# A change to a kernel

A Trainium2 kernel in raw Bass. Each change is traced through the code before it is run; then its result is given, and at the end why.

## The inputs

From the reference program:

~~~python
D_MODEL = 1024
BATCH = 1
SEQ = 256
DEPTH = 2
CHUNK = 64
N_A_LAYERS = DEPTH // 2
N_B_LAYERS = DEPTH - N_A_LAYERS
EPS = 1e-6
MA_HEADS = 8
MA_QK = 64
MA_V = D_MODEL // MA_HEADS
MA_CONV = 4
MA_QK_COLS = 2 * MA_HEADS * MA_QK
MA_PROJ = MA_QK_COLS + 2 * D_MODEL + 2 * MA_HEADS
SB_HEADS = 16
SB_DIM = D_MODEL // SB_HEADS
SB_BLOCK = 128
PEER_HEADS = 8
PEER_NKEYS = 128
PEER_EXPERTS = PEER_NKEYS * PEER_NKEYS
PEER_QDIM = 256
PEER_TOPK = 16
PEER_BLOCK = 128
N_EVEN = (DEPTH + 1) // 2
N_ODD = DEPTH // 2
DIFF_HEADS = 4
DIFF_QK_DIM = 64
DIFF_V_DIM = 2 * DIFF_QK_DIM
ATTN_Q_BLOCK = 128
MOBA_HEADS = 4
MOBA_HEAD_DIM = 128
MOBA_BLOCK = 256
MOBA_TOPK = 3
MOBA_Q_CHUNK = 64
DIFF_QK_W = DIFF_HEADS * 2 * DIFF_QK_DIM
DIFF_V_W = DIFF_HEADS * DIFF_V_DIM
MOBA_W = MOBA_HEADS * MOBA_HEAD_DIM
HY_IN_W = 2 * DIFF_QK_W + DIFF_V_W + 3 * MOBA_W
HY_MIX_W = DIFF_V_W + MOBA_W
GLA_HEADS = 4
GLA_K_W = D_MODEL // 2
GLA_V_W = D_MODEL
GLA_DK = GLA_K_W // GLA_HEADS
LN_EPS = 1e-5
def setup_inputs(seed=0):
    out = dict(first_inputs(seed))
    for name, value in second_inputs(seed + 1).items():
        if name != "x":
            out[name + "_2"] = value
    return out
def setup_inputs(seed=0):
    import zlib
    import numpy as np
    out = dict(_drawn_inputs(seed))
    spreads = {}
    factors = {'ada_b': 3.009,
     'norm_mix_g': 5.918,
     'norm_ffn_g': 4.028,
     'ma_hnorm_g': 7.322,
     'kv_ada_b': 8.0,
     'kv_norm_g': 7.892,
     'k_norm_g': 8.0,
     'sb_q_norm_g': 8.0,
     'diff_lambda_2': 2.998,
     'diff_subln_2': 30.19,
     'gla_b_gate_2': 8.0,
     'gla_norm_2': 26.594}
    for name, (base, spread) in spreads.items():
        noise = np.random.default_rng([zlib.crc32(name.encode()), seed]).standard_normal(out[name].shape)
        drawn = base * np.exp(spread * noise) if base else spread * noise
        out[name] = jnp.asarray(drawn.astype(out[name].dtype))
    for name, factor in factors.items():
        out[name] = (out[name] * factor).astype(out[name].dtype)
    return out
~~~

## The kernel

This version passes the check below. Parts that the changes do not touch are left out, as marked.

~~~python
import math
import numpy as np
import concourse.bass as bass
from concourse import mybir
from concourse.alu_op_type import AluOpType as ALU
from contextlib import ExitStack
D = 1024
T = 256
TB = T // 128
RING = 4
SPLITS = 4
EPS = 1e-6
# ... lines 13 to 24 left out
FIRST = {}
# ... lines 26 to 32 left out
ADA_ROWS = len(ADA_POS) // 8
TAIL = 3
SPLIT_TURNS = (0, 1, 2, 4, 5, 6, 7, 8)
NORMS = {"mix0": (0, 0, 1), "ffn0": (1, 3, 4), "kv": (2, 8, 9), "mix1": (3, 6, 7), "ffn1": (4, 11, 12)}
LN_TURNS = {6: 0, 7: 1, 8: 2}
# ... lines 38 to 57 left out
def build(nc, io, out):
# ... lines 59 to 66 left out
    with ctx:
# ... lines 68 to 76 left out
        hTsplit = sbuf("hT_split", [128, 2, 8, T], fp32r)
# ... lines 78 to 80 left out
        mods = sbuf("mods", [128, ADA_ROWS, 8])
        gains = sbuf("gains", [128, len(NORMS), 8])
        silu_row = sbuf("silu_c_row", [128, D])
        ln_cols = sbuf("ln_columns", [128, 2 * len(LN_TURNS), 8])
# ... lines 85 to 88 left out
        ps = ctx.enter_context(nc.psum_tensor("ps", [128, 8, 512], fp32))
# ... lines 90 to 93 left out
        normed_low = arena[:, 0:2 * D].rearrange("p (c t) -> p c t", t=T)
        normed_tok = arena[:, 3 * D:5 * D].rearrange("p (c t) -> p c t", t=T)
        HIGH, REST = 0, 1
# ... lines 97 to 119 left out
        after_dve = Chain(dve, "dve_step_done")
# ... lines 121 to 134 left out
        scale_ready = sem("scale_ready")
# ... lines 136 to 150 left out
        turned = sem("turned")
        turned_out = sem("turned_out")
# ... lines 153 to 166 left out
        def passes(out_, stationary, moving, start, stop):
            order = ((HIGH, HIGH), (HIGH, REST), (REST, HIGH))
# ... lines 169 to 172 left out
        def wide_passes(bank, stationary, moving, start, stop):
            pe.matmul(ps[:, bank, :].rearrange("p (k t) -> p k t", k=2), stationary(HIGH), moving, start=start, stop=stop, skip_group_check=True)
            return pe.matmul(ps[:, bank, 0:T], stationary(REST), moving[:, HIGH, :], start=False, stop=stop, skip_group_check=True)
# ... lines 176 to 181 left out
        def high(n, i=0, step=1):
# ... lines 183 to 186 left out
            act.activation(wsplit[:, n % SPLITS, HIGH, :], ring[:, slot(POS[n]), :], ACT.Copy).then_inc(high_ready, 1)
# ... lines 188 to 190 left out
        def rest(eng, n, i=0, step=1):
            eng.wait_ge(high_ready, i * step + (n + 1))
            w = wsplit[:, n % SPLITS]
            eng.tensor_tensor(w[:, REST, :], ring[:, slot(POS[n]), :], w[:, HIGH, :].bitcast(fp32), ALU.subtract).then_inc(split_ready, 1)
# ... lines 195 to 199 left out
        def chunk_split(turn, c):
            for m, (first, _) in enumerate(CHUNK_GROUPS):
                if turn is not None and c == first:
# ... lines 203 to 205 left out
        def outs_before(turn):
            return sum(OUT_GROUPS[:turn])
# ... lines 208 to 218 left out
        def lin_rows(n0, bank, turn=None, tail=False, split=None, split0=0, between=None, bank_free=None, rows_of=lambda part, c: hTsplit[:, part, c, :]):
            def tile(c, tb, halves=(0, 1)):
# ... lines 221 to 223 left out
                for b in range(TB) if tb is None else (tb,):
                    if c == 0 and b == 1 and bank_free is not None:
# ... lines 226 to 231 left out
            for c in range(8 - TAIL if tail else 8):
                chunk_split(turn, c)
                if split is not None:
                    pe.wait_ge(split, split0 + c + 1)
                tile(c, None).then_inc(tiles_used, 1)
                if between is not None:
                    between(c)
            def piece(n, tb, lo, hi):
                c = 8 - TAIL + n
                if tb == 0 and lo == 0:
                    if split is not None:
# ... lines 243 to 256 left out
        def lin_cols(n, dst, i=0, step=1, turn=None, moving=hTsplit):
            pe.wait_ge(split_ready, i * step + (n + 1))
            w = wsplit[:, n % SPLITS]
            for c in range(8):
                chunk_split(turn, c)
                mm = passes(dst, lambda part: w[:, part, c * 128:(c + 1) * 128], lambda part: moving[:, part, c, :], c == 0, c == 7)
            mm.then_inc(tiles_used, 1)
        def first_two_cols(n, dst, second, turn):
            w, w2 = wsplit[:, n % SPLITS], wsplit[:, (n + 1) % SPLITS]
            pe.wait_ge(split_ready, n + 1)
            for c in range(8):
                chunk_split(turn, c)
                at = slice(c * 128, (c + 1) * 128)
                mm = passes(dst, lambda part: w[:, part, at], lambda part: hTsplit[:, part, c, :], c == 0, c == 7)
# ... lines 271 to 274 left out
                for part in (HIGH, REST):
                    pe.matmul(second, w2[:, HIGH, at], hTsplit[:, part, c, :], start=c == 0 and part == HIGH, stop=False, skip_group_check=True)
            pe.wait_ge(split_ready, n + 2)
            for c in range(8):
                mm = pe.matmul(second, w2[:, REST, c * 128:(c + 1) * 128], hTsplit[:, HIGH, c, :], start=False, stop=c == 7, skip_group_check=True)
            mm.then_inc(tiles_used, 1)
        def first_two_wide(n, bank, bank2, turn):
            w, w2 = wsplit[:, n % SPLITS], wsplit[:, (n + 1) % SPLITS]
            pe.wait_ge(split_ready, n + 1)
            for c in range(8):
                chunk_split(turn, c)
                at = slice(c * 128, (c + 1) * 128)
                mm = wide_passes(bank, lambda part: w[:, part, at], hTsplit[:, :, c, :], c == 0, c == 7)
# ... lines 288 to 291 left out
                pe.matmul(ps[:, bank2, :].rearrange("p (k t) -> p k t", k=2), w2[:, HIGH, at], hTsplit[:, :, c, :], start=c == 0, stop=False, skip_group_check=True)
            pe.wait_ge(split_ready, n + 2)
            for c in range(8):
                mm = pe.matmul(ps[:, bank2, 0:T], w2[:, REST, c * 128:(c + 1) * 128], hTsplit[:, HIGH, c, :], start=False, stop=c == 7, skip_group_check=True)
# ... lines 296 to 298 left out
        def gate_w_act(src):
            act.activation(gate_w(HIGH), src, ACT.Copy).then_inc(gate_w_high, 1)
        def gate_w_dve(n, src):
            dve.wait_ge(gate_w_high, n + 1)
            dve.tensor_tensor(gate_w(REST), src, gate_w(HIGH).bitcast(fp32), ALU.subtract).then_inc(gate_w_ready, 1)
# ... lines 304 to 324 left out
        def turn_pe(n, src=tok):
            ahead, ahead_bank, behind, bank = HOLDS.get(n, (0,) * 4)
            hold_pe(ahead, ahead_bank)
            for k, (tb, c0, c1) in enumerate(((0, 0, 4), (0, 4, 8), (1, 0, 2), (1, 2, 4), (1, 4, 6), (1, 6, 8))):
                written = turn_waits(n)[k]
                if written is not None:
                    pe.wait_ge(*written)
                if k == 0 and n >= 1:
                    pe.wait_ge(turned_out, outs_before(n))
                for c in range(c0, c1):
                    mm = pe.transpose(turned_chunk(c)[:, tb * 128:(tb + 1) * 128], src[:, tb, c * 128:(c + 1) * 128], ident[:])
                if tb:
                    mm.then_inc(turned, 1)
            hold_pe(behind, bank)
        def turned_group(c0, c1):
            b, at = 4 + c0 // 2, T * (c0 % 2)
            return ps[:, b, at:at + T * (c1 - c0)].rearrange("p (c t) -> p c t", t=T)
        def turned_chunk(c):
            return ps[:, 4 + c // 2, T * (c % 2):T * (c % 2) + T]
        def turn_act(n):
            for c0, c1 in CHUNK_GROUPS:
                act.wait_ge(turned, 4 * n + c0 // 2 + 1)
                act.activation(hTsplit[:, HIGH, c0:c1], turned_group(c0, c1), ACT.Copy).then_inc(turned_out, 1)
        def turn_rest_dve(n):
            for m, (c0, c1) in enumerate(CHUNK_GROUPS):
                high, low = (hTsplit[:, k, c0:c1] for k in (HIGH, REST))
                dve.wait_ge(turned_out, outs_before(n) + (2 if m < 2 else m + 1))
                dve.tensor_tensor(low, turned_group(c0, c1), high.bitcast(fp32), ALU.subtract).then_inc(x_split_ready, 1)
        def affine_turn_act(n, scale, bias, normed):
            for c in range(8):
                if c % 2 == 0:
                    act.wait_ge(turned, 4 * n + c // 2 + 1)
                step = act.activation(normed[:, c], turned_chunk(c), ACT.Identity, scale=scale[:, c:c + 1], bias=bias[:, c:c + 1])
                if c == 0 or c % 2:
                    step.then_inc(turned_out, 1)
        def modulated_turn_act(n, norm, scaled, normed=normed_low):
            k, shift, _ = NORMS[norm]
            act.wait_ge(scale_ready, scaled)
            affine_turn_act(n, gains[:, k], mods[:, shift], normed)
        def norm_turn_dve(n, normed):
            for m, (c0, c1) in enumerate(CHUNK_GROUPS):
                high, low = (hTsplit[:, k, c0:c1] for k in (HIGH, REST))
                dve.wait_ge(turned_out, outs_before(n) + m + 1)
                after_dve(dve.tensor_copy(high, normed[:, c0:c1]))
                dve.tensor_tensor(low, normed[:, c0:c1], high.bitcast(fp32), ALU.subtract).then_inc(x_split_ready, 1)
        ss = stat[:, 10:14]
        rms_eps, ln_eps, second_bias = stat[:, 81:82], stat[:, 82:83], stat[:, 83:84]
        std = stat[:, 4:6]
        rstd = stat[:, 6:8]
        def sqrt_table_act():
            act.activation(stat[:, 8:9], ident[:, 0:1], ACT.Sqrt)
        def squares_count(k):
            return 4 * k - 2 if k else 0
        def rms_act(k, n0=None):
            def square(tb, at, columns):
                act.activation(tok[:, tb, columns], x[:, tb, columns], ACT.Square, accum_out=ss[:, at:at + 1]).then_inc(squares_ready, 1)
            def root(tb, squares, at, bias):
                act.wait_ge(squares_ready, squares_count(k) + squares)
                act.activation(std[:, tb:tb + 1], ss[:, at:at + 1], ACT.Sqrt, scale=1.0 / D, bias=bias).then_inc(rms_std, 1)
            sqrt_table_act()
            if k == 0:
                act.wait_ge(ones_set, 3)
# ... lines 387 to 414 left out
        def residual_dve(k, gate_k, gate, done_tiles, n0, rms=None, bank=0, scale=1.0):
            def gated(tb, columns):
                y = ps[:, bank + 2 * tb:bank + 2 * tb + 2, :].rearrange("p a b -> p (a b)")
                after_dve(dve.scalar_tensor_tensor(out=tok[:, tb, columns], in0=y[:, columns], scalar=scale, in1=gate[:, columns], op0=ALU.mult, op1=ALU.mult))
# ... lines 419 to 433 left out
            if rms is not None:
# ... lines 435 to 440 left out
            if rms is not None:
# ... lines 442 to 447 left out
        def ln_act(k, n0=None, turn=None, normed=None, beside=None):
            def root(tb):
                act.wait_ge(ln_var, 2 * k + tb + 1)
                act.activation(std[:, tb:tb + 1], agg[:, tb, 1:2], ACT.Sqrt, bias=ln_eps).then_inc(ln_std, 1)
            sqrt_table_act()
            if turn is None:
# ... lines 454 to 456 left out
            r = LN_TURNS[turn]
# ... lines 458 to 460 left out
            if beside is not None:
# ... lines 462 to 464 left out
            affine_turn_act(turn, ln_cols[:, 2 * r], ln_cols[:, 2 * r + 1], normed)
# ... lines 466 to 468 left out
        def ln_sum_dve(tb, columns, bank=0):
# ... lines 470 to 475 left out
        def ln_part_dve(tb, half, bank=0):
# ... lines 477 to 484 left out
        def layer_norm_dve(k, done_tiles, n0, bank=0):
# ... lines 486 to 504 left out
        def affine_steps_dve(k, turn):
            def times(tb):
                if tb == 0:
                    dve.wait_ge(turned, 4 * turn + 4)
# ... lines 509 to 515 left out
        def last_norm_dve(k, done_tiles):
# ... lines 517 to 519 left out
            def scaled(tb, columns):
# ... lines 521 to 536 left out
            scaled(0, slice(0, D)).then_inc(x_half, 1)
# ... lines 538 to 541 left out
            scaled(1, slice(0, 512)).then_inc(x_ready, 1)
            scaled(1, slice(512, D)).then_inc(x_ready, 1)
# ... lines 544 to 558 left out
        def ada_dve(a, products):
# ... lines 560 to 564 left out
            if c == 7:
                dve.wait_ge(ada_used, a + 1)
                dve.tensor_tensor(mods[:, row, :], mods[:, row, :], dots[:, row % 2], ALU.add).then_inc(mod_ready, 1)
# ... lines 568 to 572 left out
        def first_mod_out_dve(bank):
            dve.wait_ge(mod_summed, 1)
            dve.tensor_tensor(mods[:, 0, :], mods[:, 0, :], ps[:, bank, 0:8], ALU.add).then_inc(mod_ready, 1)
# ... lines 576 to 584 left out
        def scale_dve(norm):
            k, _, scale = NORMS[norm]
            dve.wait_ge(mod_ready, scale + 1)
            dve.scalar_tensor_tensor(out=gains[:, k, :], in0=mods[:, scale, :], scalar=1.0, in1=gains[:, k, :], op0=ALU.add,
                                     op1=ALU.mult).then_inc(scale_ready, 1)
        gate_rows = nc.dram_tensor("gate_rows", (3 * D,), fp32).ap()
        def gate_row_out_sp(k):
            row = GATE_ROW[k]
            sp.wait_ge(mod_ready, row + 1)
            sp.dma_start(gate_rows[(k - 1) * D:k * D].rearrange("(c p) -> p c", p=128), mods[:, row, :], allow_slow_non_contiguous=True).then_inc(gate_spread, 16)
# ... lines 595 to 606 left out
        def gate_spread_pe(k, bank):
            row = GATE_ROW[k]
            pe.wait_ge(mod_ready, row + 1)
            for c in range(8):
                mm = pe.matmul(ps[:, bank + c // 4, (c % 4) * 128:(c % 4 + 1) * 128], mods[:, row, c:c + 1].broadcast_to([128, 128]), ident[:],
# ... lines 612 to 624 left out
        def dense_pe(n0, n, jbefore, turn_n):
            def up(j, p, i, wait, turn=None):
# ... lines 627 to 630 left out
                for c in range(8):
                    chunk_split(turn, c)
                    if j == n - 1:
                        mm = passes(first_of(up_bank(j)), lambda part: w[:, part, c * 128:(c + 1) * 128], lambda part: hTsplit[:, part, c, :], c == 0, c == 7)
                    else:
                        mm = wide_passes(up_bank(j), lambda part: w[:, part, c * 128:(c + 1) * 128], hTsplit[:, :, c, :], c == 0, c == 7)
# ... lines 637 to 667 left out
        def dense_act(n0, n, jbefore, pbefore):
# ... lines 669 to 678 left out
            def hidden_top(j, i, wait):
# ... lines 680 to 682 left out
                act.activation(hidden[:, j % 3, HIGH, :], activated[:, j % 3, :], ACT.Copy).then_inc(hidden_high, 1)
# ... lines 684 to 704 left out
        def dense_dve(n0, n, jbefore, pbefore, beside):
# ... lines 706 to 715 left out
            def hidden_rest(j, i):
                dve.wait_ge(hidden_high, i * PAIRS + (jbefore + j + 1))
                dve.tensor_tensor(hidden[:, j % 3, REST, :], activated[:, j % 3, :], hidden[:, j % 3, HIGH, :].bitcast(fp32),
# ... lines 719 to 727 left out
            for k in range(PAIRS):
                step(k + 2, (2 * k + 5, 2 * k + 6), 0)
                if beside[k] is not None:
# ... lines 731 to 769 left out
        ml_sc, ml_arg_r, ml_e_r, ml_p_r, ml_pv, ml_den_d, ml_th_r, ml_sq_r, ml_ss, ml_t1_r, ml_var_r, ml_std_r, ml_r_r, ml_spread, ml_x_r, ml_xh, ml_out = (
# ... lines 771 to 774 left out
        ML_T = FIRST["mlstm"]
        ML_O = FIRST["mlstm_out"]
# ... lines 777 to 781 left out
        def mlstm_pool():
# ... lines 783 to 788 left out
            rests_pool(ML_T + 1, 3)
            pool.wait_ge(ml_gate_dve, M_READY)
            pool.dma_start(ml_rows.rearrange("(h t) -> h t", t=T), ml_M).then_inc(ml_M_moved, 16)
            for n in range(ML_T + 4, ML_T + 6):
# ... lines 793 to 795 left out
            for n in range(ML_T + 6, ML_T + 10):
                rest(pool, n)
        def mlstm_pe():
# ... lines 799 to 806 left out
            for c in range(8):
                chunk_split(0, c)
                at = GATE_COLS * (c % 4)
                mm = passes(ps[0:GATE_COLS, 2, 0:T], lambda part: ml_gate_w(part)[:, c // 4, at:at + GATE_COLS], lambda part: hTsplit[:, part, c, :],
                            c == 0, c == 7)
            mm.then_inc(ml_gates, 1)
            for c in range(8):
# ... lines 814 to 817 left out
                lin_cols(ML_T + c, ps[:, QK_BANK[c], 0:T])
# ... lines 819 to 835 left out
            lin_rows(ML_T + 8, 0, between=beside_v)
            pe.wait_ge(ml_cols_ready, 1)
            def values(h):
                pe.wait_ge(ml_p_r, h + 1)
                if h >= 2:
                    pe.wait_ge(ml_t1_r, h - 1)
                p, v, o, sums = ml_p[:, h % 2], ml_v[:, :, 128 * h:128 * h + 128], ps[:, h % 2, :], ps[0:8, 2 + h // 4, :]
                pe.matmul(o[:, 0:T], v[:, 0], p[:, 0:T], start=True, stop=False, skip_group_check=True)
                pe.matmul(o[:, 128:T], v[:, 1], p[:, T:384], start=False, stop=True, skip_group_check=True).then_inc(ml_pv, 1)
                pe.matmul(sums[:, 0:T], ml_pick[:, h, :], p[:, 0:T], start=h % 4 == 0, stop=False, skip_group_check=True)
                pe.matmul(sums[:, 128:T], ml_pick[:, h, :], p[:, T:384], start=False, stop=h % 4 == 3, skip_group_check=True).then_inc(ml_den_d, 1)
            def squares(h):
                pe.wait_ge(ml_sq_r, h + 1)
                pe.matmul(ps[0:8, 2 + h // 4, T:2 * T], ml_pick[:, h, :], ml_sq[:, h % 2], start=False, stop=h % 4 == 3,
                          skip_group_check=True).then_inc(ml_ss, 1)
            def spread(h):
                pe.wait_ge(ml_r_r, h // 4 + 1)
                if h in (2, 6):
                    pe.wait_ge(ml_x_r, h if h == 2 else 4)
                pe.matmul(ps[:, 3 if h in (4, 5) else 2, T * (h % 2):T * (h % 2) + T], ml_sel[:, h, :], ml_r[:, h // 4, :], start=True, stop=True).then_inc(ml_spread, 1)
            for h in range(8):
                if h >= 2:
                    pe.wait_ge(ml_th_r, h - 1)
                lin_cols(ML_T + 16 + h, ps[:, 6 + h % 2, 0:T])
                if h == 0:
                    pe.wait_ge(ml_v_r, 2)
                if h == 7:
                    spread(0)
                    spread(1)
                values(h)
                if h < 6:
                    scores(h + 2)
                if h:
                    squares(h - 1)
            spread(2)
            spread(3)
            squares(7)
            pe.wait_ge(ml_p_r, 8)
            pe.wait_ge(ml_th_r, 8)
            def beside_out(c):
                if c == 2:
                    pe.wait_ge(ml_t1_r, 8)
# ... lines 878 to 881 left out
            lin_rows(ML_O, 4, None, True, split=ml_out, between=beside_out, rows_of=mlstm_out)
        def mlstm_out(part, c):
            return hidden[:, c, part, :] if c < 3 else hTsplit[:, part, c, :]
        def mlstm_act():
# ... lines 886 to 888 left out
            act.activation(ml_gate_w(HIGH), ml_gate_src(), ACT.Copy).then_inc(gate_w_high, 1)
            modulated_turn_act(0, "mix0", 1)
            highs_act(ML_T, 3)
            act.wait_ge(ml_gate_dve, F_ABS)
            act.activation(ml_lnf, ml_lnf, ACT.Exp, scale=-1.0).then_inc(ml_gate_act, 1)
            act.wait_ge(ml_gate_act, F_EXP)
            act.activation(ml_lnf, ml_lnf, ACT.Ln, bias=1.0).then_inc(ml_gate_act, 1)
            def tap(c):
                act.wait_ge(tiles_used, ML_T + c + 1)
                act.activation(ml_y[:, c % 2, :], ps[:, QK_BANK[c], 0:T], ACT.Copy, scale=ml_conv_w[:, c, 3:4]).then_inc(ml_tap, 1)
# ... lines 899 to 910 left out
            high(ML_T + 3)
            for c in range(8):
                if c < 7:
# ... lines 914 to 916 left out
                    high(ML_T + c + 4)
                silu(c)
            highs_act(ML_T + 11, 2)
# ... lines 920 to 922 left out
            def decay(h):
# ... lines 924 to 926 left out
                for at, src, lo, tb in ((0, ml_arg, 0, 0), (128, ml_Mb, 128, 0), (T, ml_arg, 128, 1)):
                    step = act.activation(ml_e[:, h % 2, at:at + 128], src[:, h, lo:lo + 128], ACT.Exp, scale=-1.0, bias=ml_cols[:, tb, h:h + 1])
                step.then_inc(ml_e_r, 1)
            def out_high(h):
                act.wait_ge(ml_x_r, h + 1)
                if h == 3:
                    act.wait_ge(tiles_used, ML_T + 24)
                act.activation(mlstm_out(HIGH, h), ml_x[:, h % 2], ACT.Copy).then_inc(ml_xh, 1)
# ... lines 935 to 941 left out
            highs_act(ML_T + 13, 2)
            act.wait_ge(ml_gate_dve, M_SUM)
            act.activation(ml_nm, ml_sum, ACT.Exp, scale=-1.0).then_inc(ml_gate_act, 1)
            decay(0)
            highs_act(ML_T + 15, 2)
            decay(1)
            act.wait_ge(tiles_used, ML_T + 16)
            for tb in range(TB):
                act.activation(ml_v[:, tb], ps[:, 2 * tb:2 * tb + 2, :].rearrange("p a b -> p (a b)"), ACT.Copy).then_inc(ml_v_r, 1)
            highs_act(ML_T + 17, 2)
            for h in range(8):
                act.wait_ge(tiles_used, ML_T + 16 + h + 1)
                if h >= 2:
                    act.wait_ge(ml_t1_r, h - 1)
                act.activation(ml_th[:, h % 2], ps[:, 6 + h % 2, 0:T], ACT.Tanh, scale=0.5).then_inc(ml_th_r, 1)
# ... lines 957 to 965 left out
                if h < 5:
                    high(ML_T + 19 + h)
# ... lines 968 to 971 left out
                elif h == 6:
                    high(ML_O)
                    high(ML_O + 1)
            high(ML_O + 2)
# ... lines 976 to 978 left out
            high(ML_O + 3)
            std(1)
            for h in range(4, 8):
                high(ML_O + h)
                out_high(h)
            gate_act(0, 0, ml_gate)
        def mlstm_dve():
            dve.wait_ge(silu_c_ready, 1)
            for a in range(16):
                if a == 8:
                    dve.wait_ge(silu_row_ready, 1)
                if a < 8:
                    ada_first_dve(a, ml_acc[:, 0])
                else:
                    ada_dve(a, ml_acc[:, 1])
                if a == 3:
                    rms_rstd_dve(0, 0)
                    rms_tok_dve(0, slice(0, D))
                elif a == 8:
                    rms_rstd_dve(0, 1)
                    rms_tok_dve(1, slice(0, 512))
                    rms_tok_dve(1, slice(512, D))
                elif a == 9:
                    dve.wait_ge(mods_in, 16 * 3)
                    dve.wait_ge(ml_par, 16 * 7)
                    dve.wait_ge(gate_w_high, 1)
                    dve.tensor_tensor(ml_gate_w(REST), ml_gate_src(), ml_gate_w(HIGH).bitcast(fp32), ALU.subtract).then_inc(gate_w_ready, 1)
                    first_mod_out_dve(0)
            scale_dve("mix0")
            norm_turn_dve(0, normed_low)
            rest(dve, ML_T)
            dve.wait_ge(ml_gates, 1)
            dve.wait_ge(ml_ones_set, 3)
            after_dve(dve.tensor_scalar(ml_i, ps[0:8, 2, 0:T], ml_bif[:, 0:1], None, ALU.add))
            after_dve(dve.tensor_scalar(ml_f, ps[FORGET_AT:GATE_COLS, 2, 0:T], ml_bif[:, 1:2], None, ALU.add))
            dve.scalar_tensor_tensor(out=ml_lnf, in0=ml_f, scalar=-1.0, in1=ml_f, op0=ALU.mult, op1=ALU.max).then_inc(ml_gate_dve, 1)
            after_dve(dve.tensor_scalar(ml_hnorm, ml_hnorm, 0.5, None, ALU.mult))
            dve.wait_ge(ml_gate_act, F_LN)
            after_dve(dve.scalar_tensor_tensor(out=ml_f, in0=ml_f, scalar=0.0, in1=ml_lnf, op0=ALU.min, op1=ALU.subtract))
            after_dve(dve.tensor_tensor_scan(ml_F, ml_one, ml_f, 0.0, ALU.mult, ALU.add))
            after_dve(dve.tensor_tensor(ml_u, ml_i, ml_F, ALU.subtract))
            dve.tensor_tensor_scan(ml_M, ml_zero, ml_u, 0.0, ALU.add, ALU.max).then_inc(ml_gate_dve, 1)
            dve.wait_ge(ml_gate_dve, M_READY)
            dve.tensor_tensor(ml_sum, ml_F, ml_M, ALU.add).then_inc(ml_gate_dve, 1)
            for c in range(8):
                dve.wait_ge(ml_tap, c + 1)
                y, raw = ml_y[:, c % 2, :], ps[:, QK_BANK[c], 0:T]
                for tap in range(1, 4):
# ... lines 1027 to 1032 left out
            splits_until(dve, ML_T + 10)
            rest(dve, ML_T + 10)
# ... lines 1035 to 1044 left out
            def gated(h):
                dve.wait_ge(ml_sq_r, h + 1)
                dve.wait_ge(ml_th_r, h + 1)
# ... lines 1048 to 1065 left out
            def out_rest(h):
                dve.wait_ge(ml_xh, h + 1)
                dve.tensor_tensor(mlstm_out(REST, h), ml_x[:, h % 2], mlstm_out(HIGH, h).bitcast(fp32), ALU.subtract).then_inc(ml_out, 1)
            def two_out(h):
                out(h)
                out(h + 1)
                out_rest(h)
                out_rest(h + 1)
            ada_dve(18, ml_acc[:, 1])
            for c in range(3, 8):
                rest(dve, ML_T + 8 + c)
                ada_dve(16 + c, ml_acc[:, 1])
            weigh(0)
            rest(dve, ML_T + 16)
            for a in (24, 25):
                ada_dve(a, ml_acc[:, 1])
            rest(dve, ML_T + 17)
            for h in range(8):
                if h < 6:
                    for a in (26 + 2 * h, 27 + 2 * h):
                        ada_dve(a, ml_acc[:, 1])
                if h < 7:
                    weigh(h + 1)
                if h == 5:
                    variance(0)
                if h == 6:
                    gated(6)
                    ada_dve(38, ml_acc[:, 1])
                    rest(dve, ML_O)
                    two_out(0)
                else:
                    rest(dve, ML_T + 18 + h)
                    gated(h)
                if h == 5:
                    rstd(0)
            two_out(2)
            rest(dve, ML_O + 2)
            variance(1)
            rest(dve, ML_O + 3)
            rstd(1)
            rest(dve, ML_O + 4)
            two_out(4)
            ada_dve(39, ml_acc[:, 1])
            rest(dve, ML_O + 5)
            two_out(6)
            rest(dve, ML_O + 6)
            scale_dve("ffn0")
            rest(dve, ML_O + 7)
            residual_dve(0, 0, ml_gate, ML_O + 8, FIRST["peer0q"], 1, bank=4)
        pr = Place(start=EARLY * T, end=ROUTE)
        pr_sk, pr_iota32 = pr(2, 128), pr(128)
# ... lines 1117 to 1174 left out
        def peer_pe(l, turn):
# ... lines 1176 to 1188 left out
            for s in range(2, 16):
                pe.wait_ge(pr_q_out, 16 * l + s - 1)
                lin_cols(tq + s, ps[:, s % 2, 0:T])
                score(s - 1)
            def up(j):
# ... lines 1194 to 1197 left out
                if wide(j):
                    pe.wait_ge(split_ready, tu + j + 1)
                    w = wsplit[:, (tu + j) % SPLITS]
                    for c in range(8):
                        mm = wide_passes(4 + j % 3, lambda part: w[:, part, c * 128:(c + 1) * 128], hTsplit[:, :, c, :], c == 0, c == 7)
                    mm.then_inc(tiles_used, 1)
                else:
                    lin_cols(tu + j, ps[:, 4 + j % 3, 0:T])
# ... lines 1206 to 1259 left out
        def peer_act(l, turn, norm, scaled):
            tq, tu, td = FIRST[f"peer{l}q"], FIRST[f"up{l}"], FIRST[f"down{l}"]
            rms_act(2 * l + 1, tq)
            modulated_turn_act(turn, norm, scaled)
# ... lines 1264 to 1277 left out
            def next_high(j):
                if not added(j + 3):
                    high(tu + j + 3)
                if added(j + 4):
# ... lines 1282 to 1284 left out
                    act.activation(wsplit[:, n % SPLITS, REST, :], ring[:, slot(POS[n]), :], ACT.Copy, scale=-1.0).then_inc(negated, 1)
# ... lines 1286 to 1307 left out
            def hidden_top(j, i=0):
                if not (isinstance(i, int) and j < 3):
                    act.wait_ge(tiles_used, i * BODY + (td + j - 2))
                act.activation(hidden[:, j % 3, HIGH, :], acts(j, i), ACT.Copy).then_inc(hidden_high, 1)
# ... lines 1312 to 1331 left out
                if j == HEAD + 3:
                    act.wait_ge(pr_cols_t, l + 1)
                    for n in range(2):
                        src = ps[:, 2, T * n:T * n + T].rearrange("p (q a) -> p q a", a=STEP).unsqueeze(3).broadcast_to([128, STEPS, STEP, 2])
                        act.activation(pr_places[:, :, n], src, ACT.Copy).then_inc(pr_cols_out, 1)
            hidden_first(2)
            act.wait_ge(pr_weighted, weighted_count(l, 127))
            looped = 3 * l
            for j in range(3, 3 + (5 - looped) * BODY):
                high(td + j)
                hidden_top(j)
            if looped:
                with act.Fori(5 - looped, 5) as i:
                    for k in range(BODY):
                        high(td + 3 + k, i, BODY)
                        hidden_top(3 + k, i)
            for j in range(3 + 5 * BODY, 128):
                high(td + j)
                hidden_top(j)
        def peer_dve(l, turn):
            tq, tu, td = FIRST[f"peer{l}q"], FIRST[f"up{l}"], FIRST[f"down{l}"]
            norm_turn_dve(turn, normed_low)
            rests_dve(tq)
            dve.wait_ge(pr_par, 32 * (l + 1))
            def both(f):
                after_dve(*[f(tb) for tb in range(TB)])
            def top16(src, spare, val, idx):
                both(lambda tb: dve.max(val(tb)[:, 0:8], src(tb)))
                both(lambda tb: dve.max_index(idx(tb)[:, 0:8], val(tb)[:, 0:8], src(tb)))
                both(lambda tb: dve.match_replace(spare(tb), val(tb)[:, 0:8], src(tb), -3.0e38))
                both(lambda tb: dve.max(val(tb)[:, 8:16], spare(tb)))
                both(lambda tb: dve.max_index(idx(tb)[:, 8:16], val(tb)[:, 8:16], spare(tb)))
            for s in range(16):
                dve.wait_ge(pr_s_out, 16 * l + s + 1)
                top16(lambda tb: pr_s[:, s % 2, tb], lambda tb: pr_s2[:, tb], lambda tb: pr_val[:, tb, s], lambda tb: pr_idx[:, tb, s])
                dve.memset(stat[:, 253:254], 0.0).then_inc(pr_topped, 1)
            after_dve(dve.tensor_copy(pr_iota, pr_iota32), dve.tensor_copy(pr_idxf, pr_idx))
            for tb in range(TB):
                v = pr_val[:, tb].rearrange("p (h a) k -> p h a k", a=2)
                for a0, na, nb, at in BLOCKS:
                    last = dve.tensor_tensor(pr_cand[:, tb, :, at:at + na * nb].rearrange("p h (a b) -> p h a b", b=nb),
# ... lines 1373 to 1450 left out
            def weighted_onehots(q):
                dve.wait_ge(pr_places_r, STEPS * l + q + 1)
                step = dve.tensor_tensor(step_weights_in[:, q % 2].rearrange("p k a (j d) -> p k a j d", d=2),
# ... lines 1454 to 1456 left out
            def down_rest(j, i=0):
# ... lines 1458 to 1462 left out
                dve.tensor_tensor(hidden[:, j % 3, REST, :], acts(j, i), hidden[:, j % 3, HIGH, :].bitcast(fp32), ALU.subtract).then_inc(hidden_ready, 1)
# ... lines 1464 to 1500 left out
            if l == 0:
                for later in ("kv", "mix1", "ffn1"):
                    scale_dve(later)
            residual_dve(2 * l + 1, 3 if l else 1, edge_b, td + 128, HY_T if l else SB_T, None if l else 2, scale=1.0 / PICK_SCALE)
# ... lines 1505 to 1531 left out
        def sb_pe():
# ... lines 1533 to 1546 left out
            for c in range(8):
# ... lines 1548 to 1552 left out
                elif c >= 2:
                    lin_cols(SB_T + c, ps[:, c % 2, 0:T])
# ... lines 1555 to 1559 left out
            for c in range(8):
# ... lines 1561 to 1564 left out
                lin_cols(FIRST["sb_q"] + c, ps[:, c % 2, 0:T], moving=q_input)
# ... lines 1566 to 1625 left out
        def sb_act():
            rms_act(2, SB_T)
            modulated_turn_act(2, "kv", 3)
# ... lines 1629 to 1636 left out
            def k_std(c):
# ... lines 1638 to 1640 left out
                act.activation(k_root(c), ps[:, 2 + c % 2, 0:T], ACT.Sqrt, bias=sb_gg[:, 1:2]).then_inc(sb_std_r, 1)
            def q_in_place(n, v):
                k, shift, _ = NORMS["mix1"]
                return act.activation(v, v, ACT.Identity, scale=gains[:, k, n:n + 1], bias=mods[:, shift, n:n + 1])
            sqrt_table_act()
            act.wait_ge(sb_gg_r, 1)
            for c in range(8):
# ... lines 1648 to 1651 left out
                if c == 0:
                    act.wait_ge(scale_ready, 4)
                    act.wait_ge(turned, 4 * 3 + 2)
                    for n in range(4):
                        step = q_in_place(n, turned_chunk(n))
                        if n % 2:
                            step.then_inc(turned_out, 1)
                elif c == 1:
                    act.wait_ge(turned, 4 * 3 + 4)
                    for n in range(4, 8):
                        step = q_in_place(n, turned_chunk(n))
                        if n % 2:
                            step.then_inc(turned_out, 1)
# ... lines 1665 to 1675 left out
            def rests(h):
# ... lines 1677 to 1679 left out
                for tb in range(TB):
                    lo, hi = (0, 128) if tb == 0 else (128, 384)
                    step = act.activation(sb_f[:, h % 2, lo + tb:hi + tb], ps[:, 3 - h % 2, lo:hi], ACT.Sigmoid, scale=sb_rq[:, 1, 16 * tb + h:16 * tb + h + 1])
# ... lines 1683 to 1688 left out
            def out_high(c):
                act.wait_ge(sb_pv, 2 * c + 2)
                act.activation(hTsplit[:, HIGH, c, :], ps[:, 4 + c % 2, 0:T], ACT.Copy).then_inc(sb_oh, 1)
# ... lines 1692 to 1702 left out
            for h in range(4):
                turned_out_(h)
                rests(h + 2)
                more_high()
            act.wait_ge(tiles_used, FIRST["sb_v"] + 8)
            for odd in range(2):
                step = act.activation(sb_v[:, 0, :, odd, 64 * odd:64 * odd + 64], v_rows(0, odd), ACT.Copy)
            step.then_inc(sb_v_r, 1)
            for h in range(4, 16):
                turned_out_(h)
                if h < 14:
                    rests(h + 2)
                if h >= 6 and h % 2 == 0:
                    out_high(h // 2 - 3)
            for c in range(5, 8):
                out_high(c)
            highs_act(FIRST["sb_out"] + 3, 5)
        def sb_dve():
            norm_turn_dve(2, normed_low)
            rests_dve(SB_T)
            dve.wait_ge(sb_par, 16 * 3)
            after_dve(dve.scalar_tensor_tensor(out=sb_gg[:, 0:1], in0=sb_g[:, 0:1], scalar=-8.0, in1=sb_g[:, 1:2], op0=ALU.mult, op1=ALU.mult))
            dve.memset(sb_gg[:, 1:2], 64 * EPS).then_inc(sb_gg_r, 1)
            def q_split(high, low, src):
                after_dve(dve.tensor_copy(high, src))
                dve.tensor_tensor(low, src, high.bitcast(fp32), ALU.subtract).then_inc(sb_hq, 1)
            for m in range(4):
                dve.wait_ge(turned_out, outs_before(3) + m + 1)
                q_split(q_input[:, HIGH, 2 * m:2 * m + 2], q_input[:, REST, 2 * m:2 * m + 2], turned_group(2 * m, 2 * m + 2))
            for c in range(8):
                dve.wait_ge(sb_std_r, c + 1)
                r = k_root(c)
                after_dve(dve.reciprocal(r, r))
                dve.wait_ge(sb_raw, c + 1)
                for odd in range(2):
                    p = slice(64 * odd, 64 * odd + 64)
                    step = dve.scalar_tensor_tensor(out=sb_keys[p, 2 * c + odd, :], in0=sb_kT[p, c, :], scalar=sb_gg[p, 0:1], in1=r[p], op0=ALU.mult, op1=ALU.mult)
# ... lines 1740 to 1757 left out
            def out_rest(c):
                dve.wait_ge(sb_oh, c + 1)
                dve.tensor_tensor(hTsplit[:, REST, c, :], ps[:, 4 + c % 2, 0:T], hTsplit[:, HIGH, c, :].bitcast(fp32), ALU.subtract).then_inc(sb_or, 1)
# ... lines 1761 to 1811 left out
        def hy_pe():
            turn_pe(5, x)
            def tile(u, a):
                if u:
                    pe.wait_ge(hy_raw, 2 * u + a - 1)
                lin_cols(hy_tile(u) + a, ps[:, channel_bank(u, a), 0:T], turn=None if u or a else 5)
# ... lines 1818 to 1924 left out
        def hy_act():
# ... lines 1926 to 1935 left out
            def soft(u):
                kind, h, n = UNITS[u]
                scale = 64 ** -0.5 if kind == "d" else 128 ** -0.5
                for m in range(n):
# ... lines 1940 to 1943 left out
                    for tb in range(TB):
                        lo, hi = (0, 128) if tb == 0 else (128, 384)
                        act.activation(hy_p[:, b, lo:hi], hy_s[:, b, lo:hi], ACT.Exp, scale=scale, bias=hy_nm[:, b, 2 + tb:3 + tb],
# ... lines 1947 to 1961 left out
            def out_high(u, src):
                if OUT_AT[u] == 3:
                    act.wait_ge(tiles_used, HY_O)
                act.activation(mlstm_out(HIGH, OUT_AT[u]), src, ACT.Copy).then_inc(ml_xh, 1)
# ... lines 1966 to 2010 left out
            ln_act(0, FIRST["mlp0"], 6, normed_tok)
        def hy_dve():
# ... lines 2013 to 2042 left out
            def maxima(u):
                kind, h, n = UNITS[u]
                scale = 64 ** -0.5 if kind == "d" else 128 ** -0.5
                for m in range(n):
# ... lines 2047 to 2052 left out
                    dve.tensor_scalar(hy_nm[:, b, 2:4], hy_nm[:, b, 0:2], -scale, None, ALU.mult).then_inc(hy_nm_r, 1)
# ... lines 2054 to 2072 left out
            def out_rest(u, src):
                i = OUT_AT[u]
                dve.wait_ge(ml_xh, 8 + i + 1)
                dve.tensor_tensor(mlstm_out(REST, i), src, mlstm_out(HIGH, i).bitcast(fp32), ALU.subtract).then_inc(ml_out, 1)
# ... lines 2077 to 2085 left out
            def scaled(j):
# ... lines 2087 to 2124 left out
            scaled(0)
            scaled(1)
# ... lines 2127 to 2134 left out
            scaled(2)
# ... lines 2136 to 2139 left out
            scaled(3)
            out_rest(6, hy_o[:, 3])
            layer_norm_dve(0, HY_T + 32, FIRST["mlp0"], bank=4)
        def ln_pool(k, dst):
            if k:
                pool.wait_ge(x_affine, k)
            else:
                pool.wait_ge(x_ready, 4)
            for r, name in enumerate(("ln_mix_g", "ln_mix_b") if k % 2 == 0 else ("ln_ffn_g", "ln_ffn_b")):
                pool.dma_start(dst[:, r, :], io[name][k // 2, :].partition_broadcast(128)).then_inc(rows_in, 16)
        def mlp_pe(n, turn):
            turn_pe(turn, x)
            dense_pe(FIRST[f"mlp{n}"], 32, 256 + 32 * n, turn)
        def mlp_act(n, turn):
            dense_act(FIRST[f"mlp{n}"], 32, 256 + 32 * n, 32 * n)
            if n:
                ln_act(3)
            else:
                ln_act(1, GL_T, 7, gl_normed, gla_gate_act)
        def mlp_dve(n, turn):
            norm_turn_dve(turn, normed_tok)
            rests_dve(FIRST[f"mlp{n}"])
            times, plus = affine_steps_dve(2 * n, turn)
            dense_dve(FIRST[f"mlp{n}"], 32, 256 + 32 * n, 32 * n,
                      (None, None, lambda: times(0), lambda: plus(0), lambda: times(1), lambda: plus(1)))
            if n:
                last_norm_dve(3, FIRST["mlp1"] + 64)
            else:
                layer_norm_dve(1, FIRST["mlp0"] + 64, GL_T)
        gl = Place(2 * D, EDGE)
        gl_wl, gl_wu, gl_bg = gl(8, 16), gl(512, parts=16), gl(4)
        gl_mask, gl_norm = gl(GLA_LEVELS, 128), gl(2)
        gl_low = gl(T, parts=16)
        gl_q, gl_k, gl_b, gl_one = gl(4, T), gl(4, T), gl(4, T), gl(T)
        gl_qd, gl_kd = gl(GLA_LEVELS, 4 * T), gl(GLA_LEVELS - 1, 4 * T)
        gl_v = gl(TB, D)
        gl_normed = gl_v.rearrange("p a n -> p (a n)").rearrange("p (c t) -> p c t", t=T)
        gl_r = gl(8, T)
        gl_g, gl_l = gl(4, T), gl(4, T)
# ... lines 2179 to 2206 left out
        def gla_pe():
            turn_pe(7, x)
            def gates(c):
                if c == 0:
# ... lines 2211 to 2213 left out
                    for k in range(8):
                        chunk_split(7, k)
                        mm = passes(ps[0:16, 4, 0:T], lambda part: gate_w(part)[:, k, :], lambda part: hTsplit[:, part, k, :], k == 0, k == 7)
# ... lines 2217 to 2224 left out
            for c in range(12):
                if c >= 2:
                    pe.wait_ge(gl_cols, c - 1)
                lin_cols(GL_C + c, ps[:, 4 + c % 2, 0:T])
            def r_tile(k):
# ... lines 2230 to 2233 left out
                lin_cols(GL_R + k, ps[:, 7, 0:T])
# ... lines 2235 to 2319 left out
        def gla_act():
# ... lines 2321 to 2327 left out
            after_act(act.activation(gl_l, gl_l, ACT.Exp, scale=-1.0))
            act.activation(gl_l, gl_l, ACT.Ln, bias=1.0).then_inc(gl_ln, 1)
            highs_act(GL_T + 6, 2)
            def decay(lvl):
                act.wait_ge(gl_dec, lvl + 1)
                if lvl < GLA_LEVELS - 1:
                    first = gla_halves(lvl, gl_kd[:, lvl])[0]
                    act.activation(first, first, ACT.Exp, scale=1.0 / 16)
                second = gla_halves(lvl, gl_qd[:, lvl])[1]
                act.activation(second, second, ACT.Exp, scale=1.0 / 16).then_inc(gl_e, 1)
            def col_out(c):
                act.wait_ge(tiles_used, GL_C + c + 1)
                if c < 4:
                    dst, scale = gl_r[:, c], 1.0
                elif c % 2 == 0:
                    dst, scale = gl_q[:, (c - 4) // 2], 128 ** -0.5
                else:
                    dst, scale = gl_k[:, (c - 4) // 2], 1.0
                act.activation(dst, ps[:, 4 + c % 2, 0:T], ACT.Copy, scale=scale).then_inc(gl_cols, 1)
# ... lines 2347 to 2375 left out
            def out_high(h):
                act.wait_ge(ml_x_r, 12 + h + 1)
                for c in (2 * h, 2 * h + 1):
                    if c == 3:
                        act.wait_ge(tiles_used, GL_O)
                    act.activation(mlstm_out(HIGH, c), gl_r[:, c], ACT.Copy).then_inc(ml_xh, 1)
# ... lines 2382 to 2392 left out
            high(GL_O + 3)
            out_high(0)
            off(3)
            out_high(1)
            square(2)
            high(GL_O + 4)
            root(2, 1)
            square(3)
            out_high(2)
            high(GL_O + 5)
            root(3, 1)
            high(GL_O + 6)
            out_high(3)
            high(GL_O + 7)
            ln_act(2, FIRST["mlp1"], 8, normed_tok)
        def gla_dve():
            dve.wait_ge(gl_par, 16 * 5)
            gate_w_dve(1, gl_wl)
            norm_turn_dve(7, gl_normed)
            rests_dve(GL_T)
            rest(dve, GL_T + 3)
            dve.wait_ge(gl_zeroed, 2 * GLA_LEVELS)
            g, l = gla_flat(gl_g), gla_flat(gl_l)
            for h in range(4):
                dve.wait_ge(gl_gd, h // 2 + 1)
                last = dve.tensor_scalar(gl_g[:, h], ps[:, 6 + h // 2, T * (h % 2):T * (h % 2) + T], gl_bg[:, h:h + 1], None, ALU.add)
            after_dve(last)
            dve.scalar_tensor_tensor(out=l, in0=g, scalar=-1.0, in1=g, op0=ALU.mult, op1=ALU.max).then_inc(gl_abs, 1)
            rest(dve, GL_T + 4)
            rest(dve, GL_T + 5)
            dve.wait_ge(gl_ln, 1)
            after_dve(dve.scalar_tensor_tensor(out=g, in0=g, scalar=0.0, in1=l, op0=ALU.min, op1=ALU.subtract))
            for h in range(4):
                last = dve.tensor_tensor_scan(gl_b[:, h], gl_one, gl_g[:, h], 0.0, ALU.mult, ALU.add)
            after_dve(last)
            def differences(lvl):
                b1, b2 = gla_halves(lvl, gla_flat(gl_b))
# ... lines 2430 to 2522 left out
            def out_rest(h):
                for c in (2 * h, 2 * h + 1):
                    dve.wait_ge(ml_xh, 16 + c + 1)
                    dve.tensor_tensor(mlstm_out(REST, c), gl_r[:, c], mlstm_out(HIGH, c).bitcast(fp32), ALU.subtract).then_inc(ml_out, 1)
# ... lines 2527 to 2602 left out
        def _(eng):
# ... lines 2604 to 2607 left out
            eng.dma_start(mods[:], io["mods"]).then_inc(mods_in, 16)
            eng.dma_start(gains[:], io["gains"]).then_inc(mods_in, 16)
            eng.dma_start(ln_cols[:], io["ln_columns"]).then_inc(mods_in, 16)
# ... lines 2611 to 2635 left out
        def _(eng):
            eng.wait_ge(c_in, 16)
            eng.activation(silu_c, c_col, ACT.Silu).then_inc(silu_c_ready, 1)
            eng.wait_ge(x_in, 16)
            eng.wait_ge(consts_in, 16)
            mlstm_act()
            peer_act(0, 1, "ffn0", 2)
            sb_act()
            peer_act(1, 4, "ffn1", 5)
            hy_act()
            mlp_act(0, 6)
            gla_act()
            mlp_act(1, 8)
        @block.vector
        def _(eng):
            eng.wait_ge(consts_in, 16)
            eng.wait_ge(x_in, 16)
            mlstm_dve()
            peer_dve(0, 1)
            sb_dve()
            peer_dve(1, 4)
            hy_dve()
            mlp_dve(0, 6)
            gla_dve()
            mlp_dve(1, 8)
def row_tiles(w):
    n = w.shape[1] // D
    return w.reshape(8, 128, n, D).transpose(2, 0, 1, 3).reshape(-1, 128, D)
def col_tiles(w):
    n = w.shape[1] // 128
    return w.reshape(8, 128, n, 128).transpose(2, 1, 0, 3).reshape(-1, 128, D)
def dense_tiles(up, down):
    n = up.shape[0]
    tiles = np.empty((2 * n, 128, D), up.dtype)
    tiles[0:2] = up[0:2]
    tiles[2:2 * n - 2:2] = up[2:]
    tiles[3:2 * n - 2:2] = down[:n - 2]
    tiles[2 * n - 2:] = down[n - 2:]
    return tiles
# ... lines 2675 to 2710 left out
def lay_out(a):
# ... lines 2712 to 2734 left out
    io = {
        "stream": stream,
        "mods": columns([*bias0, *bias1[:2], *a["kv_ada_b"].reshape(2, D), *bias1[2:]]),
        "ln_columns": columns([a[f"ln_{kind}_{part}_2"][n] for kind, n in (("mix", 0), ("ffn", 0), ("mix", 1)) for part in "gb"]),
        "gains": columns([a["norm_mix_g"][0], a["norm_ffn_g"][0], a["kv_norm_g"], a["norm_mix_g"][1], a["norm_ffn_g"][1]]),
# ... lines 2740 to 2763 left out
~~~

## The check

Each version is built for the chip and then run in the instruction-level simulator with its race detector on. The run must end, and the outputs must be finite and agree with the reference within bounds. A version can fail by a data race, a semaphore race, a deadlock, NaN or inf, wrong values, a read of memory that it has not written, or a refusal by the build. The simulator fills memory that was never written with NaN and refuses most reads of bytes that still belong to an earlier tile. The race detector takes semaphore waits and drains, with what follows from them, as order. Queue order serves between TensorE's matmuls and transposes, except in the row-tile case below; on another engine it does not order a compute instruction's write after an earlier compute instruction's read, whatever the distance. It also counts as data races, when nothing orders them, two engines on one PSUM bank and 32-partition quadrant, reads included; two matmuls from different row tiles of one tiling mode into one bank and quadrant; and two Pool instructions in which different Q7 cores both read or both write the same 16 partitions, the cores being counted from each operand's start partition. A wait on an engine's compute instruction covers its earlier compute instructions. Most reads of SBUF or PSUM bytes last written under another tensor's name are refused, padding included.

## Change 1, to the kernel above

~~~diff
--- before.py
+++ after.py
@@ -361,11 +361,18 @@
             k, shift, _ = NORMS[norm]
             act.wait_ge(scale_ready, scaled)
             affine_turn_act(n, gains[:, k], mods[:, shift], normed)
-        def norm_turn_dve(n, normed):
+        def norm_turn_dve(n, normed, scale, bias, scaled=None):
             for m, (c0, c1) in enumerate(CHUNK_GROUPS):
                 high, low = (hTsplit[:, k, c0:c1] for k in (HIGH, REST))
-                dve.wait_ge(turned_out, outs_before(n) + m + 1)
-                after_dve(dve.tensor_copy(high, normed[:, c0:c1]))
+                if m == 0:
+                    if scaled is not None:
+                        dve.wait_ge(scale_ready, scaled)
+                    dve.wait_ge(turned, 4 * n + 1)
+                    after_dve(dve.tensor_scalar(hTsplit[:, HIGH, 0], turned_chunk(0), scale[:, 0:1], bias[:, 0:1], ALU.mult, ALU.add))
+                    dve.wait_ge(turned_out, outs_before(n) + 1)
+                else:
+                    dve.wait_ge(turned_out, outs_before(n) + m + 1)
+                    after_dve(dve.tensor_copy(high, normed[:, c0:c1]))
                 dve.tensor_tensor(low, normed[:, c0:c1], high.bitcast(fp32), ALU.subtract).then_inc(x_split_ready, 1)
         ss = stat[:, 10:14]
         rms_eps, ln_eps, second_bias = stat[:, 81:82], stat[:, 82:83], stat[:, 83:84]
@@ -1005,7 +1012,7 @@
                     dve.tensor_tensor(ml_gate_w(REST), ml_gate_src(), ml_gate_w(HIGH).bitcast(fp32), ALU.subtract).then_inc(gate_w_ready, 1)
                     first_mod_out_dve(0)
             scale_dve("mix0")
-            norm_turn_dve(0, normed_low)
+            norm_turn_dve(0, normed_low, gains[:, 0], mods[:, 0], 1)
             rest(dve, ML_T)
             dve.wait_ge(ml_gates, 1)
             dve.wait_ge(ml_ones_set, 3)
@@ -1348,9 +1355,9 @@
             for j in range(3 + 5 * BODY, 128):
                 high(td + j)
                 hidden_top(j)
-        def peer_dve(l, turn):
+        def peer_dve(l, turn, norm, scaled):
             tq, tu, td = FIRST[f"peer{l}q"], FIRST[f"up{l}"], FIRST[f"down{l}"]
-            norm_turn_dve(turn, normed_low)
+            norm_turn_dve(turn, normed_low, gains[:, NORMS[norm][0]], mods[:, NORMS[norm][1]], scaled)
             rests_dve(tq)
             dve.wait_ge(pr_par, 32 * (l + 1))
             def both(f):
@@ -1718,7 +1725,7 @@
                 out_high(c)
             highs_act(FIRST["sb_out"] + 3, 5)
         def sb_dve():
-            norm_turn_dve(2, normed_low)
+            norm_turn_dve(2, normed_low, gains[:, NORMS["kv"][0]], mods[:, NORMS["kv"][1]], 3)
             rests_dve(SB_T)
             dve.wait_ge(sb_par, 16 * 3)
             after_dve(dve.scalar_tensor_tensor(out=sb_gg[:, 0:1], in0=sb_g[:, 0:1], scalar=-8.0, in1=sb_g[:, 1:2], op0=ALU.mult, op1=ALU.mult))
@@ -2157,7 +2164,7 @@
             else:
                 ln_act(1, GL_T, 7, gl_normed, gla_gate_act)
         def mlp_dve(n, turn):
-            norm_turn_dve(turn, normed_tok)
+            norm_turn_dve(turn, normed_tok, ln_cols[:, 2 * LN_TURNS[turn]], ln_cols[:, 2 * LN_TURNS[turn] + 1])
             rests_dve(FIRST[f"mlp{n}"])
             times, plus = affine_steps_dve(2 * n, turn)
             dense_dve(FIRST[f"mlp{n}"], 32, 256 + 32 * n, 32 * n,
@@ -2408,7 +2415,7 @@
         def gla_dve():
             dve.wait_ge(gl_par, 16 * 5)
             gate_w_dve(1, gl_wl)
-            norm_turn_dve(7, gl_normed)
+            norm_turn_dve(7, gl_normed, ln_cols[:, 2 * LN_TURNS[7]], ln_cols[:, 2 * LN_TURNS[7] + 1])
             rests_dve(GL_T)
             rest(dve, GL_T + 3)
             dve.wait_ge(gl_zeroed, 2 * GLA_LEVELS)
@@ -2651,9 +2658,9 @@
             eng.wait_ge(consts_in, 16)
             eng.wait_ge(x_in, 16)
             mlstm_dve()
-            peer_dve(0, 1)
+            peer_dve(0, 1, 'ffn0', 2)
             sb_dve()
-            peer_dve(1, 4)
+            peer_dve(1, 4, 'ffn1', 5)
             hy_dve()
             mlp_dve(0, 6)
             gla_dve()
~~~

### Trace

1. The diff, hunk by hunk.
 - `norm_turn_dve` gains `scale`, `bias`, `scaled`. At m == 0 it waits on `scale_ready` (optional) and `turned` at 4n+1, runs a `tensor_scalar` from `turned_chunk(0)` (PSUM) into `hTsplit[:, HIGH, 0]`, then waits on `turned_out`. The `tensor_copy` stays for other m.
 - `mlstm_dve`: turn 0 with `gains[:, 0]`, `mods[:, 0]`, 1.
 - `peer_dve`: a `norm` and a `scaled` parameter; gains and mods looked up by `NORMS`.
 - `sb_dve`: turn 2, norm "kv", 3.
 - `mlp_dve`: turns 6 and 8, `ln_cols` pairs, no `scaled`.
 - `gla_dve`: turn 7, `ln_cols` pair.
 - The vector block: `peer_dve(0, 1, 'ffn0', 2)` and `peer_dve(1, 4, 'ffn1', 5)`.

2. Which chunks does group m == 0 hold? `CHUNK_GROUPS` is not printed. In `affine_turn_act` the line `if c == 0 or c % 2:` increments `turned_out` at c = 0, 1, 3, 5, 7, five times. The old DVE wait `outs_before(n) + m + 1` before a copy of `normed[:, c0:c1]` fits groups (0,1), (1,2), (2,4), (4,6), (6,8). With (0,2) as first group the wait at +1 would leave chunk 1 uncovered. `turn_rest_dve`, with `2 if m < 2 else m + 1`, agrees. So m == 0 is chunk 0 alone, and writing only `hTsplit[:, HIGH, 0]` covers the whole of `high`.

3. Do the operands carry the same affine? ACT computes `Identity` with scale `gains[:, k]` and bias `mods[:, shift]`. Turn 0: "mix0" is (0, 0, 1), so `gains[:, 0]`, `mods[:, 0]` match. Turn 1: "ffn0" is (1, 3, 4), looked up the same way. Turn 2 uses "kv", k = 2, shift = 8. Turn 4 uses "ffn1", k = 4, shift = 11. For turns 6, 7, 8, `LN_TURNS` gives r = 0, 1, 2, hence columns 0/1, 2/3, 4/5, the ones `ln_act` passes. MULT then ADD gives x·scale + bias. Any rounding difference from the ACT path stays small, since `low` is `normed - high` with the actual `high`. Values hold.

4. Can the new `scale_ready` wait hang? The increments come from this same DVE queue: mix0 gives 1, ffn0 gives 2 (before `residual_dve` at the end of `mlstm_dve`), and kv, mix1, ffn1 give 3, 4, 5 near the end of `peer_dve(0, ...)`. Each required value is issued before its wait. The bias `mods[:, 0]` of turn 0 is written by `first_mod_out_dve(0)`, whose increment is inside the `mod_ready` count 2 that `scale_dve("mix0")` awaits. `ln_cols` arrives by DMA; the wait `mods_in` at 48 in `mlstm_dve` covers all three loads. These reads are ordered.

5. Is the PSUM source complete at `turned >= 4n+1`? In `turn_pe` the parts are (0,0,4), (0,4,8), then tb = 1 with (0,2), (2,4), (4,6), (6,8). Only tb = 1 parts increment. The first, for turn 0, takes `turned` to 1 after both halves of chunks 0 and 1. For turn 4 the value is 17, for turn 8 it is 33. PE has written both token halves of chunk 0 by then. Subsequent chunk transposes of this turn go to chunks 2 to 7, which are banks 5, 6, 7. Bank 4 receives no further transpose in this turn.

6. Is the destination free? `hTsplit` HIGH chunk 0 was read by earlier PE matmuls, and PE issued those before the transpose whose increment is awaited. The Trainium skill's TensorE page states that matmuls complete in program order, so that wait covers the reads. ACT does not write this buffer in an affine turn. The subtraction then waits for `turned_out` at `outs_before(n) + 1`, so `normed[:, 0:1]` is landed, and `after_dve` orders the `high` write before its read. The SBUF side closes.

7. Who else touches the PSUM bank of `turned_chunk(0)`? `ps[:, 4 + c // 2, ...]` puts chunks 0 and 1 in bank 4, columns 0-255 and 256-511, all 128 partitions. ACT for c = 0 executes `act.wait_ge(turned, 4 * n + c // 2 + 1)`, that is 4n+1, and reads `turned_chunk(0)` from bank 4; for c = 1 it reads bank 4 again with no further wait. DVE now also awaits exactly 4n+1 and reads bank 4. The question is whether anything separates the two engines.

8. Turn 0 by hand: DVE increments `scale_ready` to 1, and its own wait on 1 passes. ACT's `act.wait_ge(scale_ready, scaled)` passes on the same value. PE takes `turned` to 1. Both engines are released by one increment. ACT's read signals `turned_out` 1 and 2, yet DVE awaits `outs_before(0) + 1` only after its `tensor_scalar` was issued. In the other direction, DVE's new instruction goes through `after_dve`, whose semaphore ACT does not await in `affine_turn_act`. No chain runs either way: ACT chunk 0, and ACT chunk 1, are both concurrent with the DVE read.

9. Does a pair of reads matter? The Trainium skill's PSUM page says two engines on one bank and quadrant collide, ScalarE read with VectorE read included, with wrong data for the colliding readers; the check counts the same pair as a race. Before the change DVE took `normed` from SBUF, so bank 4 had ACT as its only reader in these turns. In `turn_rest_dve`, where DVE does read PSUM, the count of 2 for m < 2 makes it stay behind both ACT reads of bank 4; the new branch has no such count.

10. Middle and last turns: at turn 4 DVE and ACT both await 17, with `scale_ready` 5 already reached. At turn 8 both await 33, with no scale wait on DVE. Any extra table work on ACT may delay it but is no ordering. The same unordered pair recurs in turns 1, 2, 6 and 7.

11. Weighing: operand values, the semaphore counts, the write to `hTsplit` and the read of `normed` all close. The bank 4 reads by ACT and DVE stay unordered in every affine turn, first in turn 0, with no dependence on a left-out quantity. The forecast is a PSUM bank conflict reported as a data race during the first turn.

Verdict before the run: it fails with a data race (chance of passing: 4 in 100).

### Result

The version failed with a data race.

~~~text
PsumBankConflict: PSUM bank conflict (core 0): DVE READ(ps) and the earlier Activation READ(ps) both use PSUM bank 4, partitions 0-31, and nothing orders them: the earlier instruction is Activation instruction #9 and engine DVE is only synchronized with Activation instructions through #8.
Prior Instruction I-17756 : ACT Activation wait:S[turned]>=1 out=[dt.float32@arena_set:[[34624, 128], [1, 256]]] in=[dt.float32@ps_set+2048:[[4096, 128], [1, 256]], dt.float32@mods_set:[[112, 128], [1, 1]], dt.float32@gains_set:[[40, 128], [1, 1]], 0] func=ActivationFunctionType.Identity  update:S[turned_out]++1
Current Instruction I-23342 : DVE TensorScalarPtr wait:S[turned]>=1 out=[dt.float32r@hT_split_set:[[4096, 128], [1, 256]]] in=[dt.float32@ps_set+2048:[[4096, 128], [1, 256]], dt.float32@gains_set:[[40, 128], [1, 1]], dt.float32@mods_set:[[112, 128], [1, 1]]] op0=AluOpType.mult reverse0=False op1=AluOpType.add reverse1=False apply_transpose=False is_tensor_scalar_addr=False is_scalar_tensor_tensor=False is_tensor_tensor_scan=False negate_second_output=False  update:S[dve_step_done]++1
~~~

## Trying a fix

Steps 7 to 9 found this fault. The Activation Identity out of `ps` bank 4 and the DVE TensorScalarPtr both wait only for `turned` >= 1. A repair that keeps both reads of bank 4 must order the pair; holding ACT behind the DVE read keeps chunk 0's high independent of `normed`.

~~~diff
--- before.py
+++ after.py
@@ -151,4 +151,6 @@
         turned = sem("turned")
         turned_out = sem("turned_out")
+        first_high = sem("first_high")
+        affine_turns = (0, 1, 2, 4, 6, 7, 8)
         high_ready = sem("weight_high_ready")
         split_ready = sem("weight_split_ready")
@@ -352,4 +354,5 @@
                 dve.tensor_tensor(low, turned_group(c0, c1), high.bitcast(fp32), ALU.subtract).then_inc(x_split_ready, 1)
         def affine_turn_act(n, scale, bias, normed):
+            act.wait_ge(first_high, affine_turns.index(n) + 1)
             for c in range(8):
                 if c % 2 == 0:
@@ -369,5 +372,6 @@
                         dve.wait_ge(scale_ready, scaled)
                     dve.wait_ge(turned, 4 * n + 1)
-                    after_dve(dve.tensor_scalar(hTsplit[:, HIGH, 0], turned_chunk(0), scale[:, 0:1], bias[:, 0:1], ALU.mult, ALU.add))
+                    dve.tensor_scalar(hTsplit[:, HIGH, 0], turned_chunk(0), scale[:, 0:1], bias[:, 0:1], ALU.mult, ALU.add).then_inc(first_high, 1)
+                    dve.wait_ge(first_high, affine_turns.index(n) + 1)
                     dve.wait_ge(turned_out, outs_before(n) + 1)
                 else:
~~~

ACT starts each affine turn only after the DVE read of bank 4 is complete, so both ACT reads of that bank follow it. The seven turns give `first_high` counts 1 to 7, and the DVE wait orders successive increments. New risks are one more semaphore and a wait cycle if left-out DVE work before a turn needs later ACT work. The printed order shows no such cycle, so a pass is likely. Chance of passing: 85 in 100.

The patched version passed the check.

The run confirms that ordering ACT's bank 4 reads behind the DVE read cures the fault; the patched version was not run on a chip. DVE still makes chunk 0's high from PSUM. Given up is ACT's freedom to start an affine turn before that read ends. "both wait only for `turned` >= 1" holds for the waits that the message prints on the two instructions; earlier in each queue there is also a wait for `scale_ready` >= 1. That no wait cycle arises was partly a guess at left-out lines, which the pass bears out.

## Why change 1 failed

The rule is in the message and in the Trainium skill's PSUM page: two engines on one bank and quadrant must be ordered, reads included. Before the change DVE took chunk 0 from `normed` in SBUF behind `turned_out`, so ACT alone read bank 4 in these turns.

A chip could be harmed as well. The skill page records ScalarE-read with VectorE-read as `PSUM_COLLISION`, with mostly wrong data for the colliding readers when they overlap. How often these two would overlap is not run.

The trace in hindsight. Steps 7 to 9 decided it, and they hold: one `turned` threshold for both engines, bank 4, and a `turned_out` wait placed after the DVE read. The message confirms the chunk 0 pair in turn 0.

Step 2 inferred `CHUNK_GROUPS`, which is left out, from the five `turned_out` increments at c = 0, 1, 3, 5, 7; the race does not depend on it. Step 10's recurrence in later turns was not reached by the failing run. The patched version keeps the new operands and orders the pair in all seven affine turns, and its pass agrees with step 3's clearing of the values.

To carry over. When a change makes a second engine read a PSUM chunk directly instead of an SBUF copy, check that its read and the first engine's accesses to that bank and quadrant are ordered one way or the other, not merely both placed behind the PE write that releases them.
